# mLSTM decode state update: moved the q/k sample transposes and DRAM scratch write into the prompt side task, and moved the input-gate factor from k to v

A Trainium2 kernel in Tile, reviewed for correctness before it was run.

## The reference

~~~python
import math
import jax, jax.numpy as jnp
from jax import lax
import numpy as np
D_MODEL = 2048
BATCH = 1
SEQ = 256
DEPTH = 1
DEC_BATCH = 8
DEC_SEQ = 1
PAST_LEN = 2048
PAGE_SIZE = 128
D_MIX = D_MODEL
RG_WIDTH = D_MIX // 2
RG_BLOCKS = 8
RG_BLOCK = RG_WIDTH // RG_BLOCKS
CONV_W = 4
RG_C = 8.0
ML_HEADS = 4
ML_WIDTH = D_MIX - RG_WIDTH
ML_DV = ML_WIDTH // ML_HEADS
ML_DK = ML_DV // 2
ML_CHUNK = 64
N_MEM = 256
XA_HEADS = 4
XA_DH = D_MODEL // XA_HEADS
D_FF = -(-8 * D_MODEL // (3 * 256)) * 256
EPS = 1e-6
NEG = -1e30
OFF_RGX = 0
OFF_RGG = OFF_RGX + RG_WIDTH
OFF_Q = OFF_RGG + RG_WIDTH
OFF_K = OFF_Q + ML_HEADS * ML_DK
OFF_V = OFF_K + ML_HEADS * ML_DK
OFF_O = OFF_V + ML_WIDTH
OFF_I = OFF_O + ML_WIDTH
OFF_F = OFF_I + ML_HEADS
IN_W = OFF_F + ML_HEADS
kernel_name = "hymba_rglru_mlstm_memxattn_decode_step"
def rmsnorm(x, g):
    xf = x.astype(jnp.float32)
    y = xf * lax.rsqrt(jnp.mean(xf * xf, axis=-1, keepdims=True) + EPS)
    return (y * g.astype(jnp.float32)).astype(x.dtype)
def causal_conv(x, buf, w, b):
    L = x.shape[1]
    xp = jnp.concatenate([buf.astype(x.dtype), x], axis=1)
    y = b + sum(xp[:, j:j + L] * w[j] for j in range(CONV_W))
    return y, xp[:, L:]
def block_diag(x, w, b):
    B, L, _ = x.shape
    xb = x.reshape(B, L, RG_BLOCKS, RG_BLOCK)
    return jnp.einsum('blnc,ncd->blnd', xb, w).reshape(B, L, RG_WIDTH) + b
def rglru(xr, r, i, lam, h0):
    log_a = -RG_C * r * jax.nn.softplus(-lam)
    a = jnp.exp(log_a)
    mult = jnp.sqrt(jnp.maximum(1.0 - jnp.exp(2.0 * log_a), 0.0))
    bx = mult * (i * xr)
    bx = bx.at[:, 0].add(a[:, 0] * h0)
    def comb(c1, c2):
        a1, b1 = c1
        a2, b2 = c2
        return a1 * a2, a2 * b1 + b2
    _, h = lax.associative_scan(comb, (a, bx), axis=1)
    return h, h[:, -1]
def mlstm(q, k, v, logi, logf, C0, n0, m0):
    B, L = q.shape[0], q.shape[1]
    cs = min(ML_CHUNK, L)
    pad = (-L) % cs
    nc = (L + pad) // cs
    def prep(t, fill):
        t = jnp.moveaxis(t.astype(jnp.float32), 2, 1)
        widths = [(0, 0), (0, 0), (0, pad)] + [(0, 0)] * (t.ndim - 3)
        t = jnp.pad(t, widths, constant_values=fill)
        t = t.reshape(t.shape[:2] + (nc, cs) + t.shape[3:])
        return jnp.moveaxis(t, 2, 0)
    qs, ks, vs = prep(q, 0.0), prep(k, 0.0), prep(v, 0.0)
    lis, lfs = prep(logi, NEG), prep(logf, 0.0)
    causal = jnp.tril(jnp.ones((cs, cs), dtype=bool))
    def step(carry, inp):
        C, n, m = carry
        qc, kc, vc, li, lf = inp
        bcum = jnp.cumsum(lf, axis=-1)
        logD = bcum[..., :, None] - bcum[..., None, :] + li[..., None, :]
        logD = jnp.where(causal, logD, NEG)
        inter = bcum + m[..., None]
        m_t = jnp.maximum(inter, jnp.max(logD, axis=-1))
        D = jnp.exp(logD - m_t[..., None])
        sc = jnp.exp(inter - m_t)
        qk = jnp.einsum('bhtd,bhsd->bhts', qc, kc) * D
        num = sc[..., None] * jnp.einsum('bhtd,bhdv->bhtv', qc, C) + jnp.einsum('bhts,bhsv->bhtv', qk, vc)
        den = sc * jnp.einsum('bhtd,bhd->bht', qc, n) + jnp.sum(qk, axis=-1)
        den = jnp.maximum(jnp.abs(den), jnp.exp(-m_t))
        h = num / den[..., None]
        m_new = m_t[..., -1]
        w_end = jnp.exp(bcum[..., -1:] - bcum + li - m_new[..., None])
        dec = jnp.exp(bcum[..., -1] + m - m_new)
        C_new = dec[..., None, None] * C + jnp.einsum('bhs,bhsd,bhsv->bhdv', w_end, kc, vc)
        n_new = dec[..., None] * n + jnp.einsum('bhs,bhsd->bhd', w_end, kc)
        return (C_new, n_new, m_new), h
    carry0 = (C0.astype(jnp.float32), n0.astype(jnp.float32), m0.astype(jnp.float32))
    (C, n, m), hs = lax.scan(step, carry0, (qs, ks, vs, lis, lfs))
    hs = jnp.moveaxis(hs, 0, 2).reshape(B, ML_HEADS, nc * cs, ML_DV)[:, :, :L]
    return jnp.moveaxis(hs, 1, 2), C, n, m
def mem_kv(mem, g_mem, w_k, w_v):
    B = mem.shape[0]
    mn = rmsnorm(mem, g_mem)
    mk = (mn @ w_k).reshape(B, N_MEM, XA_HEADS, XA_DH)
    mv = (mn @ w_v).reshape(B, N_MEM, XA_HEADS, XA_DH)
    return mk, mv
def layer(x, conv_buf, h0, C0, n0, m0, mk, mv,
          g_mix, w_in, conv_w, conv_b, w_rg_a, b_rg_a, w_rg_x, b_rg_x, rg_lambda,
          b_ml_i, b_ml_f, g_rg_out, g_ml_out, w_out,
          g_xa, w_xa_q, w_xa_o, g_ffn, w_ffn_gate, w_ffn_up, w_ffn_down):
    B, L, _ = x.shape
    dt = x.dtype
    xn = rmsnorm(x, g_mix)
    z = xn @ w_in
    xr, conv_new = causal_conv(z[..., OFF_RGX:OFF_RGG], conv_buf, conv_w, conv_b)
    r = jax.nn.sigmoid(block_diag(xr, w_rg_a, b_rg_a).astype(jnp.float32))
    ig = jax.nn.sigmoid(block_diag(xr, w_rg_x, b_rg_x).astype(jnp.float32))
    h_rg, h_last = rglru(xr.astype(jnp.float32), r, ig, rg_lambda.astype(jnp.float32),
                         h0.astype(jnp.float32))
    y_rg = rmsnorm((h_rg.astype(dt) * jax.nn.gelu(z[..., OFF_RGG:OFF_Q])), g_rg_out)
    q = z[..., OFF_Q:OFF_K].reshape(B, L, ML_HEADS, ML_DK)
    k = z[..., OFF_K:OFF_V].reshape(B, L, ML_HEADS, ML_DK) * (ML_DK ** -0.5)
    v = z[..., OFF_V:OFF_O].reshape(B, L, ML_HEADS, ML_DV)
    logi = (z[..., OFF_I:OFF_F] + b_ml_i).astype(jnp.float32)
    logf = jax.nn.log_sigmoid((z[..., OFF_F:IN_W] + b_ml_f).astype(jnp.float32))
    h_ml, C_new, n_new, m_new = mlstm(q, k, v, logi, logf, C0, n0, m0)
    h_ml = rmsnorm(h_ml.astype(dt), g_ml_out.reshape(ML_HEADS, ML_DV)).reshape(B, L, ML_WIDTH)
    y_ml = h_ml * jax.nn.sigmoid(z[..., OFF_O:OFF_I])
    x = x + jnp.concatenate([y_rg, y_ml], axis=-1) @ w_out
    xq = (rmsnorm(x, g_xa) @ w_xa_q).reshape(B, L, XA_HEADS, XA_DH)
    s = jnp.einsum('blhd,bmhd->bhlm', xq, mk.astype(dt)).astype(jnp.float32) * (XA_DH ** -0.5)
    p = jax.nn.softmax(s, axis=-1).astype(dt)
    o = jnp.einsum('bhlm,bmhd->blhd', p, mv.astype(dt)).reshape(B, L, D_MODEL)
    x = x + o @ w_xa_o
    xf = rmsnorm(x, g_ffn)
    x = x + (jax.nn.silu(xf @ w_ffn_gate) * (xf @ w_ffn_up)) @ w_ffn_down
    return x, (h_last.astype(dt), conv_new.astype(dt), C_new.astype(dt), n_new.astype(dt), m_new.astype(dt))
def setup_inputs(seed: int = 0) -> dict:
    key = jax.random.key(seed)
    ks = jax.random.split(key, 40)
    f32 = jnp.float32
    nrm = lambda i, shape, s: jax.random.normal(ks[i], shape, f32) * s
    gain = lambda i, shape: 1.0 + 0.05 * jax.random.normal(ks[i], shape, f32)
    a0 = jax.random.uniform(ks[10], (DEPTH, RG_WIDTH), f32, 0.9, 0.999)
    return {
        "x_prompt": nrm(0, (BATCH, SEQ, D_MODEL), 1.0),
        "x_sample": nrm(1, (DEC_BATCH, DEC_SEQ, D_MODEL), 1.0),
        "mem_prompt": nrm(2, (BATCH, N_MEM, D_MODEL), 1.0),
        "state_rg_h": nrm(3, (DEPTH, DEC_BATCH, RG_WIDTH), 0.5),
        "state_rg_conv": nrm(4, (DEPTH, DEC_BATCH, CONV_W - 1, RG_WIDTH), 1.0),
        "state_ml_C": nrm(5, (DEPTH, DEC_BATCH, ML_HEADS, ML_DK, ML_DV), 0.1),
        "state_ml_n": nrm(6, (DEPTH, DEC_BATCH, ML_HEADS, ML_DK), 0.1),
        "state_ml_m": nrm(7, (DEPTH, DEC_BATCH, ML_HEADS), 1.0),
        "cache_mem_k": nrm(8, (DEPTH, DEC_BATCH, N_MEM, XA_HEADS, XA_DH), 1.0),
        "cache_mem_v": nrm(9, (DEPTH, DEC_BATCH, N_MEM, XA_HEADS, XA_DH), 1.0),
        "g_mix": gain(11, (DEPTH, D_MODEL)),
        "w_in": nrm(12, (DEPTH, D_MODEL, IN_W), D_MODEL ** -0.5),
        "conv_w": nrm(13, (DEPTH, CONV_W, RG_WIDTH), CONV_W ** -0.5),
        "conv_b": nrm(14, (DEPTH, RG_WIDTH), 0.02),
        "w_rg_a": nrm(15, (DEPTH, RG_BLOCKS, RG_BLOCK, RG_BLOCK), RG_BLOCK ** -0.5),
        "b_rg_a": nrm(16, (DEPTH, RG_WIDTH), 0.02),
        "w_rg_x": nrm(17, (DEPTH, RG_BLOCKS, RG_BLOCK, RG_BLOCK), RG_BLOCK ** -0.5),
        "b_rg_x": nrm(18, (DEPTH, RG_WIDTH), 0.02),
        "rg_lambda": jnp.log(a0) - jnp.log1p(-a0),
        "b_ml_i": nrm(19, (DEPTH, ML_HEADS), 0.1),
        "b_ml_f": 3.0 + jax.random.uniform(ks[20], (DEPTH, ML_HEADS), f32, 0.0, 3.0),
        "g_rg_out": gain(21, (DEPTH, RG_WIDTH)),
        "g_ml_out": gain(22, (DEPTH, ML_WIDTH)),
        "w_out": nrm(23, (DEPTH, D_MIX, D_MODEL), D_MIX ** -0.5),
        "g_xa": gain(24, (DEPTH, D_MODEL)),
        "g_mem": gain(25, (DEPTH, D_MODEL)),
        "w_xa_q": nrm(26, (DEPTH, D_MODEL, D_MODEL), D_MODEL ** -0.5),
        "w_xa_k": nrm(27, (DEPTH, D_MODEL, D_MODEL), D_MODEL ** -0.5),
        "w_xa_v": nrm(28, (DEPTH, D_MODEL, D_MODEL), D_MODEL ** -0.5),
        "w_xa_o": nrm(29, (DEPTH, D_MODEL, D_MODEL), D_MODEL ** -0.5),
        "g_ffn": gain(30, (DEPTH, D_MODEL)),
        "w_ffn_gate": nrm(31, (DEPTH, D_MODEL, D_FF), D_MODEL ** -0.5),
        "w_ffn_up": nrm(32, (DEPTH, D_MODEL, D_FF), D_MODEL ** -0.5),
        "w_ffn_down": nrm(33, (DEPTH, D_FF, D_MODEL), D_FF ** -0.5),
        "g_final": gain(34, (D_MODEL,)),
    }
def reference(x_prompt, x_sample, mem_prompt, state_rg_h, state_rg_conv, state_ml_C, state_ml_n,
              state_ml_m, cache_mem_k, cache_mem_v,
              g_mix, w_in, conv_w, conv_b, w_rg_a, b_rg_a, w_rg_x, b_rg_x, rg_lambda,
              b_ml_i, b_ml_f, g_rg_out, g_ml_out, w_out,
              g_xa, g_mem, w_xa_q, w_xa_k, w_xa_v, w_xa_o,
              g_ffn, w_ffn_gate, w_ffn_up, w_ffn_down, g_final):
    dt = x_prompt.dtype
    xp, xs = x_prompt, x_sample
    Bp = xp.shape[0]
    p_st, s_st, p_mk, p_mv = [], [], [], []
    for l in range(DEPTH):
        w = (g_mix[l], w_in[l], conv_w[l], conv_b[l], w_rg_a[l], b_rg_a[l], w_rg_x[l], b_rg_x[l],
             rg_lambda[l], b_ml_i[l], b_ml_f[l], g_rg_out[l], g_ml_out[l], w_out[l],
             g_xa[l], w_xa_q[l], w_xa_o[l], g_ffn[l], w_ffn_gate[l], w_ffn_up[l], w_ffn_down[l])
        mk, mv = mem_kv(mem_prompt, g_mem[l], w_xa_k[l], w_xa_v[l])
        xp, st_p = layer(xp,
                         jnp.zeros((Bp, CONV_W - 1, RG_WIDTH), dt),
                         jnp.zeros((Bp, RG_WIDTH), dt),
                         jnp.zeros((Bp, ML_HEADS, ML_DK, ML_DV), dt),
                         jnp.zeros((Bp, ML_HEADS, ML_DK), dt),
                         jnp.zeros((Bp, ML_HEADS), dt),
                         mk, mv, *w)
        p_st.append(st_p)
        p_mk.append(mk)
        p_mv.append(mv)
        xs, st_s = layer(xs, state_rg_conv[l], state_rg_h[l], state_ml_C[l], state_ml_n[l],
                         state_ml_m[l], cache_mem_k[l], cache_mem_v[l], *w)
        s_st.append(st_s)
    y_prompt = rmsnorm(xp, g_final)
    y_sample = rmsnorm(xs, g_final)
    stk = lambda lst, j: jnp.stack([s[j] for s in lst], axis=0)
    return (y_prompt, y_sample,
            stk(p_st, 0), stk(p_st, 1), stk(p_st, 2), stk(p_st, 3), stk(p_st, 4),
            jnp.stack(p_mk, axis=0), jnp.stack(p_mv, axis=0),
            stk(s_st, 0), stk(s_st, 1), stk(s_st, 2), stk(s_st, 3), stk(s_st, 4))
_drawn_inputs = setup_inputs
def setup_inputs(seed=0):
    import zlib
    import numpy as np
    out = dict(_drawn_inputs(seed))
    spreads = {}
    factors = {'b_rg_a': 8.0, 'b_rg_x': 7.852, 'g_ml_out': 3.479, 'g_xa': 8.0, 'g_ffn': 2.679}
    for name, (base, spread) in spreads.items():
        noise = np.random.default_rng([zlib.crc32(name.encode()), seed]).standard_normal(out[name].shape)
        drawn = base * np.exp(spread * noise) if base else spread * noise
        out[name] = __import__('jax').numpy.asarray(drawn.astype(out[name].dtype))
    for name, factor in factors.items():
        out[name] = (out[name] * factor).astype(out[name].dtype)
    return out
~~~

## The kernel before

This version passed the check below.

Parts that the change does not touch are left out, as marked.

~~~python
from contextlib import ExitStack
import numpy as np
import concourse.bass as bass
import concourse.tile as tile
from concourse import mybir
from concourse._compat import with_exitstack
from concourse.masks import make_identity
F32 = mybir.dt.float32
F32R = mybir.dt.float32r
I32 = mybir.dt.int32
AF = mybir.ActivationFunctionType
OP = mybir.AluOpType
AX = mybir.AxisListType
P = 128
D = 2048
KC = D // P
T = 256
NS = 8
N = T + NS
RGB = 8
H = 4
DFF = 5632
FPARTS = (16, 16, 12)
EPS = 1e-6
SLOT = 1088
ROW = 264
LEAD = 48
XSCALE = 512.0 ** -0.5
KSCALE = 128.0 ** -0.5
_V = {}
_o = 0
for _n, _w in (("g_mix", 16), ("g_xa", 16), ("g_mem", 16), ("g_ffn", 16), ("g_final", 16),
               ("cw", 32), ("cb", 8), ("ba", 8), ("bx", 8), ("lam", 8), ("g_rg", 8), ("g_ml", 8),
               ("bi", 1), ("bf", 1), ("m0", 8), ("h0", 64), ("n0", 32), ("cst", 192)):
    _V[_n] = (_o, _w)
    _o += _w
NV = _o
STEP = object()
TCKW = {"schedule_with_timeline_sim": True}
# ... lines 40 to 59 left out
def price_act(name, n, a, k):
    p = 0.12 + n * 0.00083
    if not isinstance(k.get("scale", 1.0), float):
        p += 0.07
    return p + (0.2 if "accum_out" in k else 0)
# ... lines 65 to 69 left out
def layer_kernel(ctx: ExitStack, tc, xT, memT, vec, wrg, w_in, w_out, w_q, w_k, w_v, w_o,
                 w_gu, w_d0, w_d1, w_d2, c0T, kcT, vcT,
                 o_y, o_h, o_cp, o_cs, o_pc, o_sc, o_sn, o_m, o_k, o_v):
    nc = tc.nc
    act, dve, pe = Engine(nc.scalar, price_act), Engine(nc.vector, price_dve), Engine(nc.tensor, price_pe)
    pool_e, sp = nc.gpsimd, nc.sync
    const = ctx.enter_context(tc.tile_pool(name="const", bufs=1))
    sb = ctx.enter_context(tc.tile_pool(name="sb", bufs=1))
    psm = ctx.enter_context(tc.tile_pool(name="psm", bufs=1, space=bass.MemoryType.PSUM))
    drm = ctx.enter_context(tc.tile_pool(name="drm", bufs=1, space=bass.MemoryType.DRAM))
# ... lines 80 to 91 left out
    def B(shape, dt=F32, skip=0):
        return view(sb.tile([P, SLOT], dt, tag="B", bufs=NB, name=nm("B")), shape, skip)
    def tmp(w=N, tag="t"):
        t = sb.tile([P, N], F32, tag=tag, bufs=NT if tag == "t" else NL, name=nm(tag))
        return t[:, :w]
    def ltmp(w=N):
        return tmp(w, "lt")
    class Arr:
# ... lines 100 to 105 left out
        def __call__(self, c):
            return self.tile(c // 4)[:, c % 4, :]
# ... lines 108 to 123 left out
    NB, NT, NL, NFL = 26, 6, 3, 2
    SLACK = 0.5
    POOLC = (6, 7, 14, 15)
    fin = {}
    steps = []
    LD, LS = 3, 1
    GATES = 8
    RGAT = (37, 37, 37, 38, 38, 38, 39, 39)
# ... lines 132 to 143 left out
    def raw_half(i, h):
        raws[i, h] = sb.tile([P, 1024], F32, tag="raw", bufs=5, name=nm("raw"))
        return raws[i, h]
    def split_half(i, h, parts=1, then=None):
# ... lines 148 to 151 left out
        w = sb.tile([P, 2 * SLOT], F32R, tag="W", bufs=4, name=nm("W"))
        nr = (hi - lo) // P
        rows = w[:, LEAD: LEAD + nr * ROW].rearrange("p (r x) -> p r x", x=ROW)
        raw = raws[i, h][:, : hi - lo].rearrange("p (r x) -> p r x", x=P)
        pieces = [slice(r, r + nr // parts) for r in range(0, nr, nr // parts)]
        fused = i == GATES
        with tc.high_priority():
            for k, r in enumerate(pieces):
                src, wh, low = raw[:, r, :], rows[:, r, 0:P], rows[:, r, P: 2 * P]
                if fused:
                    wh, low, src = wh[:, :, 0:64], wh[:, :, 64:P], src[:, :, 0:64]
# ... lines 163 to 185 left out
    class Gen:
        def __init__(self, g, prio=0):
            self.g, self.done, self.prio = g, False, prio
        def run(self, go):
            while not self.done and go():
                try:
                    y = next(self.g)
                except StopIteration:
                    self.done = True
                    break
                if y is STEP:
# ... lines 197 to 202 left out
    def pump(until):
        go = lambda: dve.clock < until and act.clock < until
        for x in list(gens):
            if x.prio < 0:
                with tc.high_priority():
                    x.run(lambda: True)
            else:
                x.run(go)
            if x.done and x in gens:
                gens.remove(x)
    def finish(cond):
        for _ in range(10000):
            if cond():
                return
            drip(True)
            pump(1e12)
        raise RuntimeError("side work does not end")
# ... lines 220 to 235 left out
    def bank(tag="mm"):
        return psm.tile([P, 512], F32, tag=tag, bufs=4, name=nm(tag))
    vecs = const.tile([P, NV], F32, name="vecs")
    act.dma_start(vecs[:, 0:16], vec[:, 0:16])
    ident = const.tile([P, P], F32, name="ident")
    make_identity(nc, ident)
    ones = const.tile([P, P], F32, name="ones")
    dve.memset(ones, 1.0)
    ones_r = const.tile([P, P], F32R, name="ones_r")
    dve.tensor_copy(ones_r, ones)
    ident_r = const.tile([4, H], F32R, name="ident_r")
    dve.tensor_copy(ident_r, ident[0:4, 0:H])
    warm_act = const.tile([P, 1], F32, name="warm_act")
    act.activation(warm_act, ones[:, 0:1], AF.Square)
    def warm(n, w=None):
        ps = bank()
        for _ in range(n):
            pe.matmul(ps[:, :P], ones if w is None else w.to_broadcast([P, P]), ones, start=True, stop=True)
    warm(8)
    mask = const.tile([P, P], F32, name="mask")
    pool_e.affine_select(out=mask, in_=ones, pattern=[[1, P]], compare_op=OP.is_ge, fill=0.0,
                         base=0, channel_multiplier=-1)
    def V(name, j=0, w=1):
        o = _V[name][0] + j
        return vecs[:, o: o + w]
    def ctile(w):
        t = sb.tile([P, 16], F32, tag="c", bufs=8, name=nm("c"))
# ... lines 263 to 273 left out
    WIN = (0, P, N - P)
    def token_sums(ps, acc, o=0, step=1):
        for j, w0 in enumerate(WIN if acc.shape[-1] == N else WIN[:2]):
            i = pe.matmul(ps[:, o + j * step: o + j * step + 1], acc[:, w0: w0 + P], ones[:, 0:1],
                          start=True, stop=True)
        return i
    def spread(ps, c, n=N):
        for j in range(2 if n == T else 3):
            lo, hi = (j * P, j * P + P) if j < 2 else (T, N)
            i = pe.matmul(ps[:, lo:hi], c[j].to_broadcast([P, P]), ident[:, P - (hi - lo):], start=True, stop=True)
        return i
    def rstd_from(acc, y, n, keep=None):
        w = acc.shape[-1]
        nw = 3 if w == N else 2
        ps = bank("ax")
        token_sums(ps, acc)
        v, r = ctile(nw), ctile(nw)
# ... lines 291 to 293 left out
        yield STEP
        ps = bank("ax")
        spread(ps, [r[:, j: j + 1] for j in range(nw)], w)
        act.activation(y, ps[:, :w], AF.Copy)
# ... lines 298 to 300 left out
    def rstd_wide(acc, y, n):
# ... lines 302 to 305 left out
        yield STEP
        ps = bank("ax")
        for k in range(2):
            last = pe.matmul(ps[:, :w], ones_r, hl[:, k], start=k == 0, stop=k == 1)
# ... lines 310 to 325 left out
    def split(h, l, x, g):
        act.activation(h, x, AF.Copy, scale=g)
        dve.scalar_tensor_tensor(l, x, g, h.bitcast(F32), op0=OP.mult, op1=OP.subtract)
    def rstd_fin(ps, sums):
# ... lines 330 to 336 left out
        with tc.issue_after(sums.ins):
            state_mm(1, 1)
            state_mm(2, 0)
            state_mm(2, 1)
        ps = bank("ax")
        cols = [r[:, j: j + 1] for j in range(3)]
        spread(ps, cols)
        fin["ps"] = ps
        ps = bank("ax")
        st["spread"] = spread(ps, cols)
        act.activation(rstd, ps[:, :N], AF.Copy)
    xres = const.tile([P, KC, N], F32, name="xres")
    acc_x = const.tile([P, N], F32, name="acc_x")
    rstd = const.tile([P, N], F32, name="rstd")
# ... lines 351 to 353 left out
    def rg_coef():
        c = const.tile([P, 2 * RGB], F32, name="rgc")
# ... lines 356 to 383 left out
    cpo = const.tile([P, RGB, 3], F32, name="cpo")
    cso = const.tile([P, RGB, NS, 3], F32, name="cso")
    hlast = const.tile([P, RGB, 1 + NS], F32, name="hlast")
    def evac_rgx(n):
        def f(ps):
            if "xr" not in rg:
                rg["xr"] = Arr(RGB)
            z = B([P, 2, 292])
            zi = z[:, 0, :]
# ... lines 393 to 403 left out
    def rg_conv(n):
# ... lines 405 to 412 left out
        dve.scalar_tensor_tensor(t[:, :288], zi[:, 2:290], w[2], t[:, :288], op0=OP.mult, op1=OP.add)
        xr = rg["xr"](n)
        dve.scalar_tensor_tensor(xr[:, :T], zi[:, 3:259], w[3], t[:, :T], op0=OP.mult, op1=OP.add)
        ts = t[:, 259:291].rearrange("p (b j) -> p b j", j=4)
        dve.scalar_tensor_tensor(xr[:, T:N].rearrange("p (b j) -> p b j", j=1), smp[:, :, 3:4], w[3],
                                 ts[:, :, 0:1], op0=OP.mult, op1=OP.add)
    def rg_gen():
# ... lines 420 to 423 left out
        for n in range(RGB):
# ... lines 425 to 428 left out
            for t, j, b in ((r, 0, "ba"), (ig, 1, "bx")):
                ps = bank("ax")
                pe.matmul(ps[:, :N], wr[j][:, n, :], rg["xr"](n), start=True, stop=True)
                last = act.activation(t(n), ps[:, :N], AF.Sigmoid, bias=V(b, n))
            yield 0.1
        yield STEP
        xr, c = rg["xr"], rg["c"]
        e2 = Arr(RGB)
        for q in range(2):
            for n in range(4 * q, 4 * q + 4):
                with tc.issue_after(last.ins):
                    act.activation(e2(n), r(n), AF.Exp, scale=c[:, 8 + n: 9 + n])
                    le = act.activation(r(n), r(n), AF.Exp, scale=c[:, n: n + 1])
            dve.tensor_scalar(e2.tile(q), e2.tile(q), 1.0, -1.0, op0=OP.min, op1=OP.add)
            dve.tensor_mul(ig.tile(q), ig.tile(q), xr.tile(q))
# ... lines 444 to 447 left out
        for q in range(2):
            with tc.issue_after(ml["emc"].ins):
                act.activation(e2.tile(q), e2.tile(q), AF.Sqrt, scale=-1.0)
            dve.tensor_mul(ig.tile(q), ig.tile(q), e2.tile(q))
# ... lines 452 to 454 left out
        for n in range(RGB):
            dve.tensor_tensor_scan(h(n)[:, :T], r(n)[:, :T], ig(n)[:, :T], 0.0, op0=OP.mult, op1=OP.add)
            yield 0.6
        h0 = V("h0", 0, 64).rearrange("p (n b) -> p n b", b=NS)
        for q in range(2):
            hq, rq_, iq = (t.tile(q)[:, :, T:N] for t in (h, r, ig))
            dve.tensor_mul(hq, rq_, h0[:, 4 * q: 4 * q + 4, :])
            dve.tensor_add(hq, hq, iq)
            act.activation(hlast[:, 4 * q: 4 * q + 4, :], h.tile(q)[:, :, T - 1: N], AF.Copy)
        pool_e.dma_start(o_h, hlast)
        pool_e.dma_start(o_cp, cpo)
        pool_e.dma_start(o_cs, cso)
        yield 0.3
    acc_rg = const.tile([P, N], F32, name="acc_rg")
# ... lines 469 to 479 left out
    def rg_out():
        rr = ltmp()
        wide = rstd_wide(acc_rg, rr, RGB * P)
        next(wide)
# ... lines 484 to 496 left out
    bcs = const.tile([P, H, 16], F32, name="bcs")
    def evac_if(ps):
        R = Arr(7)
# ... lines 500 to 510 left out
    mrow = const.tile([4, 1 + NS], F32, name="mrow")
    gcol = const.tile([P, 2, H], F32, name="gcol")
    emc = const.tile([P, 3 * H], F32, name="emc")
    den = const.tile([P, 3 * H], F32, name="den")
    def ml_gates():
        R = ml["R"]
# ... lines 517 to 519 left out
        act.activation(e, e, AF.Exp)
        yield 0.4
        log1p(lf, e)
        yield 6.0
        dve.tensor_scalar(u, u, 0.0, None, op0=OP.min)
        dve.tensor_sub(lf, u, lf)
        one = ones[0:4, 0:1].to_broadcast([4, T])
        dve.tensor_tensor_scan(b[:, :T], one, lf[:, :T], 0.0, op0=OP.mult, op1=OP.add)
        dve.tensor_sub(g[:, :T], li[:, :T], b[:, :T])
        dve.tensor_tensor_scan(M[:, :T], g[:, :T], g[:, :T], 0.0, op0=OP.max, op1=OP.max)
        dve.tensor_add(b[:, :T], b[:, :T], M[:, :T])
        dve.tensor_scalar(M[:, :T], M[:, :T], -1.0, None, op0=OP.mult)
        mhl = ml["mhl"] = B([P, 2, T], F32R)[0:4]
        act.activation(mhl[:, 0], M[:, :T], AF.Copy)
        dve.tensor_sub(mhl[:, 1], M[:, :T], mhl[:, 0].bitcast(F32))
        dve.tensor_copy(mrow[:, 0:1], b[:, T - 1: T])
        s = slice(T, N)
        dve.tensor_add(lf[:, s], lf[:, s], V("m0", 0, 8)[0:4])
        dve.tensor_max(b[:, s], lf[:, s], li[:, s])
        dve.tensor_copy(mrow[:, 1:], b[:, s])
        x16 = e[:, 0:16]
        dve.tensor_sub(x16[:, 0:8], lf[:, s], b[:, s])
        dve.tensor_sub(x16[:, 8:16], li[:, s], b[:, s])
        pool_e.dma_start(o_m, mrow)
        yield 3.0
        while "le" not in rg:
            yield STEP
        with tc.issue_after(rg["le"].ins):
            act.activation(x16, x16, AF.Exp)
        yield STEP
        ps = bank("ax")
        i4 = ident[0:4, 0:4]
        for j in range(2):
            pe.transpose(ps[:, 64 + 4 * j: 68 + 4 * j], g[:, j * P: j * P + P], i4)
        for j, w0 in enumerate(WIN):
            pe.transpose(ps[:, 72 + 4 * j: 76 + 4 * j], b[:, w0: w0 + P], i4)
        for h in range(H):
            pe.matmul(ps[:, h * 16: h * 16 + 16], ident[0:4, h: h + 1].to_broadcast([4, P]), x16,
                      start=True, stop=True)
        act.activation(bcs, ps[:, 0:64].rearrange("p (h j) -> p h j", j=16), AF.Copy)
        act.activation(gcol, ps[:, 64:72].rearrange("p (j h) -> p j h", h=H), AF.Copy)
        ml["emc"] = act.activation(emc, ps[:, 72:84], AF.Exp, scale=-1.0)
        yield 0.1
    def evac_qk(j):
        def f(ps):
            if j == 0:
                ml["qk"] = Arr(8)
            if j < 4:
                dve.tensor_mul(ml["qk"](j), ps[:, :N], rstd)
            else:
                dve.scalar_tensor_tensor(ml["qk"](j), ps[:, :N], KSCALE, rstd, op0=OP.mult, op1=OP.mult)
            if j == 7:
                ml["sg"] = side(ml_sample(), 3)
                side(ml_prompt(), 2)
                side(ml_values(), 2)
                ml["pg"] = side(ml_heads(), 2)
        return f
    def evac_v(j):
        def f(ps):
            if j == 0:
                ml["v"] = Arr(8)
            dve.tensor_mul(ml["v"](j), ps[:, :N], rstd)
            ml["vn"] = j + 1
        return f
    hT = {}
    def ml_prompt():
        qk = ml["qk"]
        yield STEP
        kt = B([P, 2, H, P])
        for tb in range(2):
            ps = bank("ax")
            for h in range(H):
                pe.transpose(ps[:, h * P: h * P + P], qk(4 + h)[:, tb * P: tb * P + P], ident)
            act.activation(kt[:, tb].rearrange("p h d -> p (h d)"), ps, AF.Copy)
            yield STEP
        while "gates" not in ml or not ml["gates"].done:
            yield STEP
        mhl = ml["mhl"]
        for h in range(H):
            sel = ident_r[:, h: h + 1].to_broadcast([4, P])
            bc = bank("ax")
            pe.matmul(bc[:, :T], sel, mhl[:, 0], start=True, stop=False)
            pe.matmul(bc[:, :T], sel, mhl[:, 1], start=False, stop=True)
            sps = bank("ax")
            q, k = qk(h), qk(4 + h)
            pe.matmul(sps[:, 0:256], k[:, 0:P], q[:, 0:T], start=True, stop=True)
            pe.matmul(sps[:, 256:384], k[:, P:T], q[:, P:T], start=True, stop=True)
            w = B([P, 1024])
            E, Pm, kw = w[:, 0:384], w[:, 384:768], w[:, 768:1024]
            ml["w", h] = (Pm, kw, E[:, 0:P])
            yield STEP
            dve.tensor_scalar(E[:, 0:256], bc[:, 0:T], gcol[:, 0, h: h + 1], 0.0, op0=OP.add, op1=OP.min)
            dve.tensor_scalar(E[:, 256:384], bc[:, P:T], gcol[:, 1, h: h + 1], 0.0, op0=OP.add, op1=OP.min)
            act.activation(E, E, AF.Exp)
            dve.tensor_mul(E[:, 0:128], E[:, 0:128], mask)
            dve.tensor_mul(E[:, 256:384], E[:, 256:384], mask)
            dve.tensor_mul(Pm, sps[:, 0:384], E)
            dve.tensor_add(E[:, 0:P], Pm[:, P:T], Pm[:, 256:384])
            act.activation(kw[:, 0:P], kt[:, 0, h, :], AF.Copy, scale=E[:, 255:256])
            act.activation(kw[:, P:T], kt[:, 1, h, :], AF.Copy, scale=E[:, 383:384])
            yield 1.0
            ml["pn"], ml["pi", h] = h + 1, st["i"]
    def ml_values():
        vts = ml["vts"] = [B([P, 2, 2, 258]), B([P, 2, 2, 258])]
        for t in vts:
            dve.memset(t[:, :, :, 256:258], 1.0)
        for h in range(H):
            while ml.get("vn", 0) < 2 * h + 2:
                yield STEP
            ps = bank("ax")
            for tb in range(2):
                for vb in range(2):
                    o = (tb * 2 + vb) * P
                    pe.transpose(ps[:, o: o + P], ml["v"](2 * h + vb)[:, tb * P: tb * P + P], ident)
            vt = vts[h // 2][:, :, h % 2, :]
            ml["vt", h] = vt
            act.activation(vt[:, :, 0:256], ps.rearrange("p (t v) -> p t v", t=2), AF.Copy)
            ml["vtn"] = h + 1
            yield STEP
    kspill = drm.tile([P, H, T], F32, name="kspill")
    vspill = drm.tile([2, P, 4 * 258], F32, name="vspill")
    def ml_heads():
        hT["t"] = Arr(8)
        hh = hT["t"]
        one = ones[:, 0:1]
        for h in range(H):
            while min(ml.get("pn", 0), ml.get("vtn", 0)) <= h:
                yield STEP
            while st["i"] < ml["pi", h] + 3:
                yield STEP
            vt = ml["vt", h]
            Pm, kw, p2 = ml["w", h]
            nps = bank("ax")
            for vb in range(2):
                o = vb * T
                pe.matmul(nps[:, o: o + T], vt[:, 0, vb * P: vb * P + P], Pm[:, 0:256], start=True, stop=False)
                pe.matmul(nps[:, o + P: o + T], vt[:, 1, vb * P: vb * P + P], Pm[:, 256:384],
                          start=False, stop=True)
            sp.dma_start(kspill[:, h, :], kw)
            if h % 2:
                sp.dma_start(vspill[h // 2], ml["vts"][h // 2].rearrange("p t h v -> p (t h v)"))
            dps = bank("ax")[:, 0:2]
            pe.matmul(dps[:, 0:1], Pm[:, 0:P], one, start=True, stop=True)
            pe.matmul(dps[:, 1:2], p2, one, start=True, stop=True)
            for vb in range(2):
                act.activation(hh(2 * h + vb)[:, 0:T], nps[:, vb * T: vb * T + T], AF.Copy)
            act.activation(den[:, 3 * h: 3 * h + 2], dps, AF.Abs)
        yield STEP
    cn = {}
    def state_load():
        cn["k"], cn["o"] = B([P, H, T]), B([P, H, 258])
        cn["v"] = [B([P, 2, 2, 258]), B([P, 2, 2, 258])]
        sp.dma_start(cn["k"], kspill)
        for q in range(2):
            sp.dma_start(cn["v"][q].rearrange("p t h v -> p (t h v)"), vspill[q])
    def state_mm(h, tb):
        if tb == 0:
            cn["ps"] = bank()
        pe.matmul(cn["ps"][:, 0:258], cn["k"][:, h, tb * P: tb * P + P], cn["v"][h // 2][:, tb, h % 2, :],
                  start=tb == 0, stop=tb == 1)
        if tb == 1:
            act.activation(cn["o"][:, h, :], cn["ps"][:, 0:258], AF.Copy)
    def state_store(lo, hi):
        sp.dma_start(o_pc[:, lo:hi, :], cn["o"][:, lo:hi, :])
    snew = const.tile([P, H, NS], F32, name="snew")
    nums = const.tile([P, 8, NS], F32, name="nums")
    def ml_sample():
        while not ml["gates"].done:
            yield STEP
        qk = ml["qk"]
        ks, qs = qk.tile(1)[:, :, T:N], qk.tile(0)[:, :, T:N]
        sc, Dg = bcs[:, :, 0:8], bcs[:, :, 8:16]
        x = ltmp(64)
        kd, qc = (x[:, o: o + 32].rearrange("p (h b) -> p h b", b=NS) for o in (0, 32))
        dve.tensor_mul(kd, ks, Dg)
        dve.tensor_copy(qc, qs)
        n0 = V("n0", 0, 32).rearrange("p (h b) -> p h b", b=NS)
        dve.tensor_mul(snew, n0, sc)
        dve.tensor_add(snew, snew, kd)
        pool_e.dma_start(o_sn, snew)
        qn_ = ltmp(152)
        dve.memset(qn_[:, 0:120], 0.0)
        dve.tensor_mul(qn_[:, 120:152].rearrange("p (h b) -> p h b", b=NS), snew, qc)
        yield 0.6
        yield STEP
        ps = bank("ax")
        for h in range(H):
            pe.matmul(ps[:, h: h + 1], qn_[:, 8 * h: 8 * h + P], ones[:, 0:1], start=True, stop=True)
        pe.transpose(ps[0:64, 128:256], x, ident)
        yield STEP
        rows = ltmp(128)
        act.activation(rows[0:64, :], ps[0:64, 128:256], AF.Copy)
        act.activation(den.rearrange("p (h j) -> p h j", j=3)[:, :, 2:3],
                       ps[:, 0:4].rearrange("p (h j) -> p h j", j=1), AF.Abs)
        scr = drm.tile([64, P], F32, name="scr")
        pool_e.dma_start(scr, rows[0:64, :])
        yield 0.5
        def fetch(h, b4):
            C, kq = B([P, 4, 2, P]), B([P, 2, 4, P])
            pool_e.dma_start(C, c0T[h, :, b4 * 4: b4 * 4 + 4])
            for j in range(2):
                r0 = j * 32 + h * 8 + b4 * 4
                src = scr[r0: r0 + 4, :].rearrange("b d -> (b d)")
                pool_e.dma_start(kq[:, j].rearrange("p b d -> p (b d)"), src.partition_broadcast(P))
            return C, kq
        ahead = fetch(0, 0)
        yield STEP
        for h in range(H):
            while ml.get("vn", 0) < 2 * h + 2:
                yield STEP
            for b4 in range(2):
                C, kq = ahead
                n = 2 * h + b4 + 1
                if n < 2 * H:
                    ahead = fetch(n // 2, n % 2)
                for bb in range(4):
                    b = b4 * 4 + bb
                    t2 = tmp(256).rearrange("p (v d) -> p v d", d=P)
                    for vb in range(2):
                        act.activation(t2[:, vb, :], kq[:, 0, bb, :], AF.Copy,
                                       scale=ml["v"](2 * h + vb)[:, T + b: T + b + 1])
                    dve.scalar_tensor_tensor(C[:, bb], C[:, bb], sc[:, h, b: b + 1], t2, op0=OP.mult, op1=OP.add)
                    for vb in range(2):
                        dve.scalar_tensor_tensor(t2[:, 0, :], C[:, bb, vb, :], 1.0, kq[:, 1, bb, :], op0=OP.mult,
                                                 op1=OP.mult, accum_out=nums[:, 2 * h + vb, b: b + 1])
                    yield 0.8
                pool_e.dma_start(o_sc[h, :, b4 * 4: b4 * 4 + 4], C)
        yield 0.1
    def ml_norm():
        while not (ml["pg"].done and ml["sg"].done) or st["i"] < 33:
            yield STEP
        hh = hT["t"]
        a = B([P, H, N])
        for h in range(H):
            for vb in range(2):
                act.activation(hh(2 * h + vb)[:, T:N], nums[:, 2 * h + vb, :], AF.Copy)
            sumsq(a[:, h, :], hh(2 * h), True)
            sumsq(a[:, h, :], hh(2 * h + 1), False)
            yield 0.35
        yield STEP
        ps = bank("ax")
        r, v, f = ctile(12), ctile(12), ctile(12)
        def sums(h):
            i = token_sums(ps, a[:, h, :], 3 * h)
            if h == 0:
                dve.tensor_max(r.rearrange("p (h j) -> p j h", j=3), den.rearrange("p (h j) -> p j h", j=3),
                               emc.rearrange("p (j h) -> p j h", h=H))
                dve.reciprocal(r, r)
                dve.tensor_mul(v, r, r)
            if h == H - 1:
                dve.scalar_tensor_tensor(v, ps[:, 0:12], 1.0 / 256, v, op0=OP.mult, op1=OP.mult)
                dve.tensor_scalar(v, v, EPS, None, op0=OP.add)
                rsqrt(v, f)
                dve.tensor_mul(f, f, r)
            return i
        fp = bank("ax")
        hl = B([P, 2, N], F32R)[0:4]
        def turn():
            fj = f.rearrange("p (h j) -> p j h", j=3)
            for j, w0 in enumerate((0, P, T)):
                w = min(P, N - w0)
                i = pe.matmul(fp[0:4, w0: w0 + w], fj[:, j, :], ident[:, P - w:], start=True, stop=True)
            act.activation(hl[:, 0], fp[0:4, :N], AF.Copy)
            dve.tensor_sub(hl[:, 1], fp[0:4, :N], hl[:, 0].bitcast(F32))
            return i
        def scale(h):
            ps = bank("ax")
            sel = ident_r[:, h: h + 1].to_broadcast([4, P])
            for k in range(2):
                i = pe.matmul(ps[:, :N], sel, hl[:, k], start=k == 0, stop=k == 1)
            with tc.issue_after(st["low"].ins):
                for vb in range(2):
                    dve.tensor_mul(hh(2 * h + vb), hh(2 * h + vb), ps[:, :N])
            ml["nn"] = h + 1
            return i
        for h in range(H):
            later(lambda h=h: sums(h), after=1)
        for h in range(H):
            if h == 0:
                later(turn, after=19)
            k = later(lambda h=h: scale(h), after=1 if h else 6)
        while k[1]:
            yield STEP
    def evac_o(j):
        def f(ps):
            z = tmp()
# ... lines 806 to 832 left out
    rx = lambda c: st["xn"](c)
    first = [bank("ax"), bank("ax"), bank(), bank()]
    def pe_first(q):
        def f(i):
# ... lines 837 to 883 left out
    def final(m):
        def f(ps):
# ... lines 886 to 891 left out
            else:
# ... lines 893 to 896 left out
                with tc.high_priority():
# ... lines 898 to 900 left out
                    for lo, hi in ((0, P), (P, N)):
                        dve.tensor_add(acc_x[:, lo:hi], acc_x[:, lo:hi], sq[:, lo:hi])
                sums = bank("ax")
                last = token_sums(sums, acc_x)
            act.activation(st["y"](m), x, AF.Copy, scale=V("g_final", m))
            if m == 0:
                act.activation(warm_act, acc_x[:, 0:1], AF.Sqrt)
# ... lines 908 to 913 left out
    def mem_gen():
        raw = Arr(KC, T)
        for i in range(4):
            pool_e.dma_start(raw.tile(i), memT[:, i * 4: i * 4 + 4, :])
        yield STEP
        yield STEP
        acc = ltmp(T)
        for c in range(KC):
            sumsq(acc, raw(c), c == 0)
            if c % 3 == 2:
                yield STEP
        r = ltmp(T)
        yield STEP
        yield from rstd_wide(acc, r, D)
# ... lines 928 to 939 left out
    qsm = const.tile([P, KC, NS], F32, name="qsm")
    osm = const.tile([P, KC, NS], F32, name="osm")
    ssm = const.tile([P, H, NS], F32, name="ssm")
# ... lines 943 to 955 left out
    def dec_k():
        for h in range(H):
            while qn["n"] < 4 * h + 4:
                yield STEP
            for b in range(NS):
# ... lines 961 to 963 left out
                kc = B([P, 4, T])
                pool_e.dma_start(kc, kcT[h, b])
                w = sb.tile([P, 264], F32, tag="dw", bufs=2, name=nm("dw"))
                wr = sb.tile([P, 2, T], F32R, tag="dr", bufs=2, name=nm("dr"))
                vc = B([P, 4, T])
                pool_e.dma_start(vc, vcT[h, b])
                acc = w[:, 0:T]
                q = [qsm[:, 4 * h + c, b: b + 1] for c in range(4)]
                act.activation(acc, kc[:, 0, :], AF.Copy, scale=q[0])
                for c in range(1, 4):
                    dve.scalar_tensor_tensor(acc, kc[:, c, :], q[c], acc, op0=OP.mult, op1=OP.add)
                act.activation(wr[:, 0], acc, AF.Copy)
                pool_e.tensor_sub(wr[:, 1], acc, wr[:, 0].bitcast(F32))
                pairs.append((h, b, w, vc, (wr[:, 0], wr[:, 1])))
                yield 1.1
    def dec_v():
        done, cur = 0, None
        while done < H * NS:
            nxt = None
            if pairs:
                nxt = pairs.pop(0)
                ps = bank("ax")
                for k, x in enumerate(nxt[4]):
                    pe.matmul(ps[:, :T], ones_r, x, start=k == 0, stop=k == 1)
# ... lines 988 to 995 left out
            dve.tensor_scalar(mx, mx, -XSCALE, None, op0=OP.mult)
            act.activation(p, ps[:, :T], AF.Exp, scale=XSCALE, bias=mx, accum_out=ssm[:, h, b: b + 1])
            yield 0.5
            for c in range(4):
# ... lines 1000 to 1002 left out
            done += 1
            if done % NS == 0:
                dve.reciprocal(ssm[:, h, :], ssm[:, h, :])
                for c in range(4):
# ... lines 1007 to 1014 left out
    def evac_k(h, j):
        def f(ps):
# ... lines 1017 to 1020 left out
            dve.tensor_add(t, t, ps[:, :T])
            pool_e.dma_start(o_k[:, 4 * h + j, :], t)
            kh, kl = kv["k", h](j)
            act.activation(kh, t, AF.Copy)
            pool_e.tensor_sub(kl, t, kh.bitcast(F32))
            if j == 3:
                st["att", h] = side(attend(h), 1)
# ... lines 1028 to 1045 left out
    def evac_vm(h):
        def f(vps):
# ... lines 1048 to 1050 left out
            for tb in range(2):
# ... lines 1052 to 1054 left out
                act.activation(vf[:, tb, :], vps[tb], AF.Copy)
                pool_e.dma_start(o_v[tb * P: tb * P + P, h * 512: h * 512 + 512], vf[:, tb, :])
            kv["vn"] = h + 1
        return f
    def attend(h):
        qh, ql = B([P, 4, T], F32R), B([P, 4, T], F32R)
        q = qn["t"].tile(h)
# ... lines 1062 to 1065 left out
        K = kv["k", h]
        pt = B([P, 2, 2, T])
        p, sm = pt[:, 0], pt[:, 1, 0, 0:8]
        for tb in range(2):
            ps = bank("ax")
            s = slice(tb * P, tb * P + P)
            for c in range(4):
# ... lines 1073 to 1076 left out
            dve.tensor_scalar(mx, mx, -XSCALE, None, op0=OP.mult)
            act.activation(p[:, tb, :], ps[:, :T], AF.Exp, scale=XSCALE, bias=mx, accum_out=su)
            yield 0.5
        for tb in range(2):
# ... lines 1081 to 1084 left out
        yield STEP
        ps = bank("ax")
        for mb in range(2):
            for tb in range(2):
                o = mb * T + tb * P
                pe.transpose(ps[:, o: o + P], p[:, tb, mb * P: mb * P + P], ident)
        yield STEP
        pp = B([P, 2, 2, T], F32R)
# ... lines 1093 to 1101 left out
        for c in range(4):
            ps = bank("ax")
            for mb in range(2):
                s = slice(c * P, c * P + P)
# ... lines 1106 to 1113 left out
    def pe_k(i):
        ps = bank()
        w = W(i)
        for c in range(KC):
            wh, wl = w(c)
            last = c == KC - 1
            if last:
                pe.matmul(ps[:, :T], wl, rm(c)[0], start=False, stop=False, skip_group_check=True)
            pe.matmul(ps, wh, st["mem"].both(c), start=c == 0, stop=last, skip_group_check=True)
            if not last:
                pe.matmul(ps[:, :T], wl, rm(c)[0], start=False, stop=False, skip_group_check=True)
        return ps
    for h in range(H):
# ... lines 1127 to 1232 left out
    def first_norm():
        ps = bank("ax")
        v, r = ctile(3), ctile(3)
        def sums():
# ... lines 1237 to 1239 left out
            return i
        def scale():
            i = spread(ps, [r[:, j: j + 1] for j in range(3)])
            act.activation(rstd, ps[:, :N], AF.Copy)
            return i
        later(sums, after=10)
        k = later(scale, after=9)
        while k[1]:
            yield STEP
# ... lines 1249 to 1300 left out
    for lo, hi in ((0, 1), (1, 2), (2, 4), (4, 6), (6, 8), (8, 10), (10, 12), (12, 16)):
        if lo == 12:
            state_store(3, 4)
        for c in range(lo, hi):
            e, r = (pool_e, rstd) if c in POOLC else (dve, fin["ps"][:, :N])
            e.tensor_mul(st["y"](c), st["y"](c), r)
        sp.dma_start(o_y[:, lo:hi, :], st["y"].tile(lo // 4)[:, lo % 4: lo % 4 + hi - lo, :])
_OUTS = [("o_y", (P, KC, N)), ("o_h", (P, RGB, 1 + NS)), ("o_cp", (P, RGB, 3)), ("o_cs", (P, RGB, NS, 3)),
         ("o_pc", (P, H, 258)), ("o_sc", (H, P, NS, 2, P)), ("o_sn", (P, H, NS)), ("o_m", (4, 1 + NS)),
         ("o_k", (P, KC, T)), ("o_v", (T, D))]
def _blocks(w, m=P):
    k, mm = w.shape
    return np.ascontiguousarray(w.reshape(k // P, P, mm // m, m).transpose(2, 1, 0, 3)).reshape(mm // m, P, -1)
def _layout(i):
# ... lines 1315 to 1329 left out
    put("m0", f("state_ml_m")[0].T)
    put("h0", f("state_rg_h")[0].reshape(NS, RGB, P).transpose(2, 1, 0).reshape(P, 64))
    put("n0", f("state_ml_n")[0].transpose(2, 1, 0).reshape(P, 32))
    put("cst", f("state_rg_conv")[0].reshape(NS, 3, RGB, P).transpose(3, 2, 0, 1).reshape(P, 192))
    w_in = f("w_in")[0]
    gates = np.zeros((D, P), np.float32)
# ... lines 1336 to 1345 left out
    c0 = f("state_ml_C")[0]
    kc = f("cache_mem_k")[0].reshape(NS, T, H, 4, P).transpose(2, 0, 4, 3, 1)
    vc = f("cache_mem_v")[0].reshape(NS, T, H, 4, P).transpose(2, 0, 4, 3, 1)
    a = {
        "xT": x.reshape(N, KC, P).transpose(2, 1, 0),
# ... lines 1351 to 1362 left out
        "w_d2": _blocks(wd[4096:]),
        "c0T": c0.reshape(NS, H, P, 2, P).transpose(1, 4, 0, 3, 2),
        "kcT": kc,
        "vcT": vc,
    }
    return {k: np.ascontiguousarray(v) for k, v in a.items()}
def kernel(**inputs):
# ... lines 1370 to 1373 left out
    args = [nc.dram_tensor(k, v.shape, mybir.dt.from_np(v.dtype), kind="ExternalInput").ap()
            for k, v in arrays.items()]
    args += [nc.dram_tensor(k, s, F32, kind="ExternalOutput").ap() for k, s in _OUTS]
# ... lines 1377 to 1380 left out
    y = g["o_y"].transpose(2, 1, 0).reshape(N, D)
    hl_ = g["o_h"].transpose(2, 1, 0).reshape(1 + NS, RGB * P)
    pc, m = g["o_pc"], g["o_m"]
    c = np.ascontiguousarray
    return (
# ... lines 1386 to 1393 left out
        c(hl_[None, 1:]),
        c(g["o_cs"].transpose(2, 3, 1, 0).reshape(1, NS, 3, RGB * P)),
        c(g["o_sc"].transpose(2, 0, 4, 3, 1).reshape(1, NS, H, P, 256)),
        c(g["o_sn"].transpose(2, 1, 0)[None]),
        c(m[:, 1:].T[None]),
    )
~~~

## The change

The decode step broadcasts per-sample k and q rows through a small DRAM scratch tensor, and that round trip used to start only after the gates were finished because k carried the gate factor `Dg`. The change transposes and spills raw k and q in `ml_prompt`, ahead of its wait for the gates, so the spill overlaps the gate chain. `ml_sample` can then start its first `fetch` as soon as the gates are done. The factor `Dg` is applied to the v columns instead, in a small double-buffered tile `vds`, which leaves the outer product k·v·Dg unchanged.

~~~diff
--- before.py
+++ after.py
@@ -581,11 +581,22 @@
             dve.tensor_mul(ml["v"](j), ps[:, :N], rstd)
             ml["vn"] = j + 1
         return f
     hT = {}
+    scr = drm.tile([64, P], F32, name="scr")
     def ml_prompt():
         qk = ml["qk"]
         yield STEP
+        xr = ltmp(64)
+        for j in range(2):
+            dve.tensor_copy(xr[:, 32 * (1 - j): 32 * (1 - j) + 32].rearrange("p (h b) -> p h b", b=NS),
+                            qk.tile(j)[:, :, T:N])
+        yield STEP
+        ps = bank("ax")
+        pe.transpose(ps[0:64, 0:P], xr, ident)
+        rows = ltmp(128)
+        act.activation(rows[0:64, :], ps[0:64, 0:P], AF.Copy)
+        pool_e.dma_start(scr, rows[0:64, :])
         kt = B([P, 2, H, P])
         for tb in range(2):
             ps = bank("ax")
             for h in range(H):
@@ -682,39 +693,15 @@
     def state_store(lo, hi):
         sp.dma_start(o_pc[:, lo:hi, :], cn["o"][:, lo:hi, :])
     snew = const.tile([P, H, NS], F32, name="snew")
     nums = const.tile([P, 8, NS], F32, name="nums")
+    vds = const.tile([P, 2, 2, NS], F32, name="vds")
     def ml_sample():
         while not ml["gates"].done:
             yield STEP
         qk = ml["qk"]
         ks, qs = qk.tile(1)[:, :, T:N], qk.tile(0)[:, :, T:N]
         sc, Dg = bcs[:, :, 0:8], bcs[:, :, 8:16]
-        x = ltmp(64)
-        kd, qc = (x[:, o: o + 32].rearrange("p (h b) -> p h b", b=NS) for o in (0, 32))
-        dve.tensor_mul(kd, ks, Dg)
-        dve.tensor_copy(qc, qs)
-        n0 = V("n0", 0, 32).rearrange("p (h b) -> p h b", b=NS)
-        dve.tensor_mul(snew, n0, sc)
-        dve.tensor_add(snew, snew, kd)
-        pool_e.dma_start(o_sn, snew)
-        qn_ = ltmp(152)
-        dve.memset(qn_[:, 0:120], 0.0)
-        dve.tensor_mul(qn_[:, 120:152].rearrange("p (h b) -> p h b", b=NS), snew, qc)
-        yield 0.6
-        yield STEP
-        ps = bank("ax")
-        for h in range(H):
-            pe.matmul(ps[:, h: h + 1], qn_[:, 8 * h: 8 * h + P], ones[:, 0:1], start=True, stop=True)
-        pe.transpose(ps[0:64, 128:256], x, ident)
-        yield STEP
-        rows = ltmp(128)
-        act.activation(rows[0:64, :], ps[0:64, 128:256], AF.Copy)
-        act.activation(den.rearrange("p (h j) -> p h j", j=3)[:, :, 2:3],
-                       ps[:, 0:4].rearrange("p (h j) -> p h j", j=1), AF.Abs)
-        scr = drm.tile([64, P], F32, name="scr")
-        pool_e.dma_start(scr, rows[0:64, :])
-        yield 0.5
         def fetch(h, b4):
             C, kq = B([P, 4, 2, P]), B([P, 2, 4, P])
             pool_e.dma_start(C, c0T[h, :, b4 * 4: b4 * 4 + 4])
             for j in range(2):
@@ -722,12 +709,32 @@
                 src = scr[r0: r0 + 4, :].rearrange("b d -> (b d)")
                 pool_e.dma_start(kq[:, j].rearrange("p b d -> p (b d)"), src.partition_broadcast(P))
             return C, kq
         ahead = fetch(0, 0)
+        kd = ltmp(32).rearrange("p (h b) -> p h b", b=NS)
+        dve.tensor_mul(kd, ks, Dg)
+        n0 = V("n0", 0, 32).rearrange("p (h b) -> p h b", b=NS)
+        dve.tensor_mul(snew, n0, sc)
+        dve.tensor_add(snew, snew, kd)
+        pool_e.dma_start(o_sn, snew)
+        qn_ = ltmp(152)
+        dve.memset(qn_[:, 0:120], 0.0)
+        dve.tensor_mul(qn_[:, 120:152].rearrange("p (h b) -> p h b", b=NS), snew, qs)
+        yield 0.6
+        yield STEP
+        ps = bank("ax")
+        for h in range(H):
+            pe.matmul(ps[:, h: h + 1], qn_[:, 8 * h: 8 * h + P], ones[:, 0:1], start=True, stop=True)
+        yield STEP
+        act.activation(den.rearrange("p (h j) -> p h j", j=3)[:, :, 2:3],
+                       ps[:, 0:4].rearrange("p (h j) -> p h j", j=1), AF.Abs)
         yield STEP
         for h in range(H):
             while ml.get("vn", 0) < 2 * h + 2:
                 yield STEP
+            vd = vds[:, h % 2]
+            dve.tensor_mul(vd, ml["v"].tile(h // 2)[:, h % 2 * 2: h % 2 * 2 + 2, T:N],
+                           Dg[:, h: h + 1, :].to_broadcast([P, 2, NS]))
             for b4 in range(2):
                 C, kq = ahead
                 n = 2 * h + b4 + 1
                 if n < 2 * H:
@@ -736,9 +743,9 @@
                     b = b4 * 4 + bb
                     t2 = tmp(256).rearrange("p (v d) -> p v d", d=P)
                     for vb in range(2):
                         act.activation(t2[:, vb, :], kq[:, 0, bb, :], AF.Copy,
-                                       scale=ml["v"](2 * h + vb)[:, T + b: T + b + 1])
+                                       scale=vd[:, vb, b: b + 1])
                     dve.scalar_tensor_tensor(C[:, bb], C[:, bb], sc[:, h, b: b + 1], t2, op0=OP.mult, op1=OP.add)
                     for vb in range(2):
                         dve.scalar_tensor_tensor(t2[:, 0, :], C[:, bb, vb, :], 1.0, kq[:, 1, bb, :], op0=OP.mult,
                                                  op1=OP.mult, accum_out=nums[:, 2 * h + vb, b: b + 1])
~~~

## The check

The check is the build for the chip, then a run in the instruction-level simulator with its race detector on. The run must end, and the outputs must be finite and agree with the reference within bounds. The ways it can end:

A. it passes
B. a data race: two accesses to the same memory (SBUF, PSUM or DRAM) that nothing orders, a PSUM bank conflict among them
C. a semaphore race: a wait that different increments can meet, or an increment or clear that is not ordered with a wait and can change what the wait sees
D. deadlock or hang: instructions wait on each other for ever, whether the build finds the cycle, the simulator stops, or the run times out
E. NaN or inf turns up in an output or on the way
F. wrong values: finite, but they differ from the reference by more than the check allows
G. a read of memory that was never written or still holds another tile's data, or an access out of bounds
H. the build refuses the kernel: no space, an operand or instruction that the hardware rules do not allow, or a check of the builder such as low-precision accumulation
I. the chip stops the program with an error

## The review, before the run

**Order of the scratch write and the first read (least trusted).** `scr` is now written in `ml_prompt` and read in `ml_sample`. Tile orders the read after the write only if the write is traced first.

The only guard in `ml_sample` is `while not ml["gates"].done`; nothing tests that `ml_prompt` has passed `pool_e.dma_start(scr, rows[0:64, :])`. `ml_prompt` reaches that line on its third resume, after two `yield STEP`. The call `side(ml_sample(), 3)` comes before `side(ml_prompt(), 2)`, but the priorities suggest that `ml_prompt` runs first within a pump.

The order therefore holds if the gates finish no earlier than about the third pump after `evac_qk(7)`. Otherwise `fetch(0, 0)` reads a DRAM tile that was never written.

- The gates block is index 8, and q/k presumably occupy the eight steps after it.
- `ml_gates` carries about 10 µs of yields.
- It also waits on `"le" not in rg`, which follows eight convolutions and sixteen sigmoids.
- With DVE also busy on weight splits, the gates plausibly end at or after the last q/k step.
- `ml_prompt` already put its `kt` transposes ahead of a wait for the gates, which fits gates that finish late.

The order probably holds, but it rests on the side-work schedule and on no explicit condition.

**Layout.** `32 * (1 - j)` puts k (`qk.tile(1)`) in columns 0:32 and q in 32:64. `fetch` uses `r0 = j * 32 + h * 8 + b4 * 4`, with j=0 for k and j=1 for q. This matches the old `kd`/`qc` order.

**Transpose and PSUM.** `xr` is [128, 64] and the output is `ps[0:64, 0:P]`. Only those 64 partitions are read, so nothing unwritten is touched. The bank comes from the rotating "ax" tag of four and is consumed at once. `xr` is copied a STEP before PE needs it.

**Algebra.** The old term was (k·Dg)·v and the new one is k·(v·Dg). `bcs` is produced by a broadcast matmul, so every partition holds `Dg[h, b]` and scaling v along its own partitions is valid. `snew` still uses `kd = ks * Dg`. `qn_` now multiplies by `qs` directly, with the same values.

**Indices of `vd`.** `ml["v"](2h+vb)` is tile (2h+vb)//4 = h//2, chunk 2·(h%2)+vb, which the slice `h % 2 * 2: h % 2 * 2 + 2` selects. The `vn` wait requires 2h+2, so both chunks are written. `Dg[:, h: h + 1, :].to_broadcast([P, 2, NS])` is a zero-step middle dimension on an input, which is legal.

**Reuse of `vds`.** The slot is h%2. Head h+2 rewrites the slot that head h's ACT scales read. It is an ordinary tile, so Tile orders that WAR.

**"lt" slots (3).** `xr` dies at the transpose, which is traced before the write to `rows`. `kd` dies at the add, before `qn_`. Peak use is no worse than the old `x`, `qn_`, `rows`.

**"B" slots (26).** `fetch(0, 0)` takes its two slots a few steps sooner. The pool is heavily used, so an allocation cycle is conceivable. The gate arrays and the RG temporaries `e2` and `xr` should be released without needing v, so progress looks available.

**SBUF space.** `vds` adds 2·2·8·4 = 128 bytes per partition. The visible tiles sum to about 211.8 kB, against the roughly 208 KiB (212,992 bytes) that the Trainium skill's SBUF page gives as usable on trn2. That is tight, but the addition is small.

**Same scratch semantics.** The DRAM tile, the GpSimd queue and the partition-broadcast reads are unchanged. With the write traced first, Tile supplies the completion wait.

**Numerics.** Only one fp32 product is reassociated, and `Dg` is an exponential of a value at most zero.

Chances: A 61%, B 2%, C 1%, D 8%, E 6%, F 3%, G 13%, H 5%, I 1%.

Forecast: A

## The result

The version produced NaN or inf.

~~~text
NonfiniteError: scr_106 has 65536 nan elements, 100%
~~~

## The repair

A later version passed the same check. Against the failing version:

~~~diff
--- before.py
+++ after.py
@@ -590,18 +590,19 @@
         for j in range(2):
             dve.tensor_copy(xr[:, 32 * (1 - j): 32 * (1 - j) + 32].rearrange("p (h b) -> p h b", b=NS),
                             qk.tile(j)[:, :, T:N])
         yield STEP
         ps = bank("ax")
         pe.transpose(ps[0:64, 0:P], xr, ident)
         rows = ltmp(128)
         act.activation(rows[0:64, :], ps[0:64, 0:P], AF.Copy)
         pool_e.dma_start(scr, rows[0:64, :])
+        ml["scr"] = True
         kt = B([P, 2, H, P])
         for tb in range(2):
             ps = bank("ax")
             for h in range(H):
                 pe.transpose(ps[:, h * P: h * P + P], qk(4 + h)[:, tb * P: tb * P + P], ident)
             act.activation(kt[:, tb].rearrange("p h d -> p (h d)"), ps, AF.Copy)
             yield STEP
         while "gates" not in ml or not ml["gates"].done:
             yield STEP
@@ -703,18 +704,20 @@
         sc, Dg = bcs[:, :, 0:8], bcs[:, :, 8:16]
         def fetch(h, b4):
             C, kq = B([P, 4, 2, P]), B([P, 2, 4, P])
             pool_e.dma_start(C, c0T[h, :, b4 * 4: b4 * 4 + 4])
             for j in range(2):
                 r0 = j * 32 + h * 8 + b4 * 4
                 src = scr[r0: r0 + 4, :].rearrange("b d -> (b d)")
                 pool_e.dma_start(kq[:, j].rearrange("p b d -> p (b d)"), src.partition_broadcast(P))
             return C, kq
+        while "scr" not in ml:
+            yield STEP
         ahead = fetch(0, 0)
         kd = ltmp(32).rearrange("p (h b) -> p h b", b=NS)
         dve.tensor_mul(kd, ks, Dg)
         n0 = V("n0", 0, 32).rearrange("p (h b) -> p h b", b=NS)
         dve.tensor_mul(snew, n0, sc)
         dve.tensor_add(snew, snew, kd)
         pool_e.dma_start(o_sn, snew)
         qn_ = ltmp(152)
         dve.memset(qn_[:, 0:120], 0.0)
~~~

## Which parts matter

Each of these was run through the same check:

- only the part of the repair at lines 599 to 599 (from `kt = B([P, 2, H, P])`) of the failing version: produced NaN or inf, as before
- only the part of the repair at lines 712 to 712 (from `ahead = fetch(0, 0)`) of the failing version: was refused by the build ("RuntimeError: side work does not end /   line 1387, in kernel: layer_kernel(tc, *args) /   line 1285, in layer_kernel: e(x)")

## Why

The change split one task's work between two. Before it, `ml_sample` wrote `scr` and then read it, so the write was always traced first. After it, `ml_prompt` holds the write, `pool_e.dma_start(scr, rows[0:64, :])`, and `ml_sample` holds the first read, `ahead = fetch(0, 0)`.

These tasks are Python generators resumed while the kernel is being traced, and Tile takes dependencies from the order of tracing. `ml_sample` tests only `while not ml["gates"].done` before the fetch. `ml_prompt` must pass two `yield STEP` lines before the write. Nothing makes the first wait for the second.

In the failing run `ml_sample` passed its gates test first, so the read was traced before any write to `scr`. Tile then has no write to order that read after. The later write is ordered against it as write-after-read, which is an order, only the wrong way round. That fits a result with no race reported.

The count in the message fits the fetch. Each scratch DMA reads `scr[r0: r0 + 4, :]`, which is 4 × 128 = 512 elements. `partition_broadcast(P)` repeats them 128 times: 512 × 128 = 65536. All of them are NaN because the simulator fills unwritten memory with NaN, and none of those four rows had been written. The first such read in code order is j=0 of `fetch(0, 0)`, rows 0 to 3. The message names the tensor and not the rows.

The repair has two halves, and the runs of parts show that both are needed.

- `ml["scr"] = True` alone still gave NaN. The flag emits no instruction and nothing read it.
- `while "scr" not in ml:` with its `yield STEP` alone failed the build with "side work does not end". The condition never became false, and `finish` gave up after its 10000 turns.

Together they cure the fault. The flag is set only after the write is traced, so the fetch is traced later and Tile makes it wait for the write's completion. `ml_prompt` waits for nothing but steps before its write, so the new wait can end. Later fetches follow the first in the same generator and need no guard of their own. The lines `kt = B([P, 2, H, P])` and `ahead = fetch(0, 0)` only mark where the new lines go.

The rest of the change, the k/q column order, the move of `Dg` onto v and the `vds` buffer, passed unaltered in the repaired version and has no part in the fault.

The evidence does not settle in which pump the gates ended, or how far `ml_prompt` had come by then. The bodies of `side`, of the STEP branch in `run` and of the main loop are left out. If the gates were already done when `evac_qk(7)` started both tasks, `ml_sample` would need no further step and `ml_prompt` two.

## On a chip

Yes, it would do harm: the fetch would run before the write and load whatever bytes the scratch held, so unless those bytes happened to be the right ones (left by an earlier run on the same inputs, say), at least head 0, samples 0 to 3 would get a wrong `o_sc` and wrong `nums`, possibly finite and with no error. This rests on the code and its trace order; it was not run on a chip.

## The review in hindsight

The review named the right place and the right mechanism: it said that no condition orders the write before the fetch and that an early fetch would read a tile never written. It still chose A, with 13% on G and 6% on E.

The step that went wrong was to take the condition in "The order therefore holds if the gates finish no earlier than about the third pump" as probably met, because the gates "plausibly end at or after the last q/k step". That was a guess about a schedule, and gates that end at that step would still be too early for the condition. "The priorities suggest that `ml_prompt` runs first" was no firmer: the printed `pump` walks `gens` in list order and only singles out `x.prio < 0`, and how `side` places a task in `gens` is left out.

The printed code was enough to hold the doubt open. Before its first touch of `scr`, `ml_sample` has one test and no mandatory step, while `ml_prompt` has two. Neighbouring hand-offs into a task have a flag: `ml["pn"]`, `ml["vtn"]`, `ml["vn"]`, `"le" not in rg`. The new hand-off through `scr` had none.

The line "With the write traced first, Tile supplies the completion wait" is right as a conditional, but its condition is the one that was left unproven.

## What to carry to other kernels

When a change moves a producer and its consumer into different trace-time tasks, look for an explicit condition that the producer's line has been traced; automatic dependencies follow trace order and cannot repair a read traced first. Estimated finishing times are no substitute for such a condition. Check both halves of the guard: here a flag that nobody tested left the NaN, and a wait on a flag that nobody set made the build fail. In the report, compare the element count with the size of one transfer to find the access.
